# Filler matmuls on the tensor engine around the layer-norm steps (`pe_norm`, new `pe_fill`)

A Trainium2 kernel in raw Bass, reviewed for correctness before it was run.

## The reference

~~~python
import math, functools
import jax, jax.numpy as jnp
from jax import lax
import numpy as np
D_MODEL = 1024
BATCH = 1
SEQ = 128
DEPTH = 2
DEC_BATCH = 1
DEC_SEQ = 512
PAST_LEN = 128
GRID_W = 64
N_MIXERS = 2
N_ATTN_LAYERS = (DEPTH + 1) // 2
N_SSM_LAYERS = DEPTH // 2
N_HEADS = 16
N_KV_HEADS = 4
HEAD_DIM = 64
Q_WIDTH = N_HEADS * HEAD_DIM
KV_WIDTH = N_KV_HEADS * HEAD_DIM
WINDOW = 128
BLOCK = 128
ROPE_BASE = 10000.0
SSM_WIDTH = D_MODEL
SSM_GROUP = 16
N_GROUPS = SSM_WIDTH // SSM_GROUP
STATE = 64
SSM_CHUNK = 128
D_FF = -(-8 * D_MODEL // (3 * 256)) * 256
DN_ALPHA = (2 * DEPTH) ** 0.25
DN_BETA = (8 * DEPTH) ** -0.25
LN_EPS = 1e-5
NEG_INF = -1e30
kernel_name = "hybrid_swa_s5_diffusion_step"
def layer_norm(x, g, b):
    xf = x.astype(jnp.float32)
    mu = jnp.mean(xf, -1, keepdims=True)
    var = jnp.mean(jnp.square(xf - mu), -1, keepdims=True)
    return ((xf - mu) * lax.rsqrt(var + LN_EPS) * g + b).astype(x.dtype)
def ada_params(cvec, w, b):
    m = (jax.nn.silu(cvec) @ w + b).reshape(cvec.shape[0], 6, 1, D_MODEL)
    return [m[:, i] for i in range(6)]
def modulate(x, shift, scale):
    return x * (1 + scale) + shift
def swiglu(h, w1, w3, w2):
    return (jax.nn.silu(h @ w1) * (h @ w3)) @ w2
def trunk_layer(x, mods, mixer, ln_g, ln_b, w1, w3, w2):
    sh1, sc1, g1, sh2, sc2, g2 = mods
    out, extra = mixer(modulate(x, sh1, sc1))
    x = layer_norm(DN_ALPHA * x + g1 * out, ln_g[0], ln_b[0])
    x = layer_norm(DN_ALPHA * x + g2 * swiglu(modulate(x, sh2, sc2), w1, w3, w2), ln_g[1], ln_b[1])
    return x, extra
def split_qkv(h, w):
    n, t, _ = h.shape
    qkv = h @ w
    q = qkv[..., :Q_WIDTH].reshape(n, t, N_HEADS, HEAD_DIM)
    k = qkv[..., Q_WIDTH:Q_WIDTH + KV_WIDTH].reshape(n, t, N_KV_HEADS, HEAD_DIM)
    v = qkv[..., Q_WIDTH + KV_WIDTH:].reshape(n, t, N_KV_HEADS, HEAD_DIM)
    return q, k, v
def sink_softmax(s, sink):
    m = jnp.maximum(jnp.max(s, -1, keepdims=True), sink)
    p = jnp.exp(s - m)
    return p / (jnp.sum(p, -1, keepdims=True) + jnp.exp(sink - m))
def axial_rope_angles(t):
    n_rows = t // GRID_W
    row = jnp.repeat(jnp.arange(n_rows, dtype=jnp.float32), GRID_W)
    col = (jnp.arange(t) % GRID_W).astype(jnp.float32)
    nfreq = HEAD_DIM // 4
    inv = jnp.power(ROPE_BASE, -jnp.arange(nfreq, dtype=jnp.float32) / nfreq)
    return row[:, None] * inv, col[:, None] * inv
def rotate_half(x, ang):
    x1, x2 = jnp.split(x, 2, -1)
    c = jnp.cos(ang)[None, :, None, :].astype(x.dtype)
    s = jnp.sin(ang)[None, :, None, :].astype(x.dtype)
    return jnp.concatenate([x1 * c - x2 * s, x1 * s + x2 * c], -1)
def apply_axial_rope(x, ang_row, ang_col):
    xr, xc = jnp.split(x, 2, -1)
    return jnp.concatenate([rotate_half(xr, ang_row), rotate_half(xc, ang_col)], -1)
def context_attention(q, k, v, sink):
    n, L = q.shape[:2]
    g = N_HEADS // N_KV_HEADS
    qb = q.reshape(n, L // BLOCK, BLOCK, N_KV_HEADS, g, HEAD_DIM).swapaxes(0, 1)
    sink_b = sink.astype(jnp.float32).reshape(1, N_KV_HEADS, g, 1, 1)
    scale = HEAD_DIM ** -0.5
    def one_block(qj):
        s = jnp.einsum('nqkgd,nskd->nkgqs', qj, k, preferred_element_type=jnp.float32) * scale
        p = sink_softmax(s, sink_b).astype(v.dtype)
        return jnp.einsum('nkgqs,nskd->nqkgd', p, v)
    o = lax.map(one_block, qb)
    return o.swapaxes(0, 1).reshape(n, L, Q_WIDTH)
def latent_attention(q_rot, q_plain, k_rot, v, k_ctx, v_ctx, sink):
    n, t = q_rot.shape[:2]
    g = N_HEADS // N_KV_HEADS
    L = k_ctx.shape[1]
    kp = jnp.pad(k_rot, ((0, 0), (BLOCK, BLOCK), (0, 0), (0, 0)))
    vp = jnp.pad(v, ((0, 0), (BLOCK, BLOCK), (0, 0), (0, 0)))
    sink_b = sink.astype(jnp.float32).reshape(1, N_KV_HEADS, g, 1, 1)
    scale = HEAD_DIM ** -0.5
    q_offs = jnp.arange(BLOCK)
    k_offs = jnp.arange(3 * BLOCK) - BLOCK
    def one_block(j):
        start = j * BLOCK
        qr = lax.dynamic_slice_in_dim(q_rot, start, BLOCK, axis=1).reshape(n, BLOCK, N_KV_HEADS, g, HEAD_DIM)
        qp = lax.dynamic_slice_in_dim(q_plain, start, BLOCK, axis=1).reshape(n, BLOCK, N_KV_HEADS, g, HEAD_DIM)
        kj = lax.dynamic_slice_in_dim(kp, start, 3 * BLOCK, axis=1)
        vj = lax.dynamic_slice_in_dim(vp, start, 3 * BLOCK, axis=1)
        qpos = start + q_offs
        kpos = start + k_offs
        valid = (kpos[None, :] >= 0) & (kpos[None, :] < t) & (jnp.abs(qpos[:, None] - kpos[None, :]) <= WINDOW)
        s_loc = jnp.einsum('nqkgd,nskd->nkgqs', qr, kj, preferred_element_type=jnp.float32) * scale
        s_loc = jnp.where(valid, s_loc, NEG_INF)
        s_ctx = jnp.einsum('nqkgd,nskd->nkgqs', qp, k_ctx, preferred_element_type=jnp.float32) * scale
        p = sink_softmax(jnp.concatenate([s_ctx, s_loc], -1), sink_b).astype(v.dtype)
        return (jnp.einsum('nkgqs,nskd->nqkgd', p[..., :L], v_ctx)
                + jnp.einsum('nkgqs,nskd->nqkgd', p[..., L:], vj))
    o = lax.map(one_block, jnp.arange(t // BLOCK))
    return o.swapaxes(0, 1).reshape(n, t, Q_WIDTH)
def ctx_attn_mixer(h, w_qkv_a, w_o_a, sink_a):
    q, k, v = split_qkv(h, w_qkv_a)
    return context_attention(q, k, v, sink_a) @ w_o_a, (k, v)
def lat_attn_mixer(h, k_ctx, v_ctx, ang_row, ang_col, w_qkv_a, w_o_a, sink_a):
    q, k, v = split_qkv(h, w_qkv_a)
    o = latent_attention(apply_axial_rope(q, ang_row, ang_col), q,
                         apply_axial_rope(k, ang_row, ang_col), v, k_ctx, v_ctx, sink_a)
    return o @ w_o_a, None
def s5_discretise(lam_re, lam_im, log_dt, b_re, b_im):
    lam_re = lam_re.astype(jnp.float32)
    lam_im = lam_im.astype(jnp.float32)
    dt = jnp.exp(log_dt.astype(jnp.float32))[:, None]
    mag = jnp.exp(lam_re * dt)
    a_re = mag * jnp.cos(lam_im * dt)
    a_im = mag * jnp.sin(lam_im * dt)
    den = lam_re ** 2 + lam_im ** 2
    nr, ni = a_re - 1.0, a_im
    coef_re = ((nr * lam_re + ni * lam_im) / den)[..., None]
    coef_im = ((ni * lam_re - nr * lam_im) / den)[..., None]
    b_re = b_re.astype(jnp.float32)
    b_im = b_im.astype(jnp.float32)
    bb_re = coef_re * b_re - coef_im * b_im
    bb_im = coef_re * b_im + coef_im * b_re
    return a_re, a_im, bb_re, bb_im
def complex_linear_combine(e1, e2):
    a1r, a1i, b1r, b1i = e1
    a2r, a2i, b2r, b2i = e2
    return (a2r * a1r - a2i * a1i, a2r * a1i + a2i * a1r,
            a2r * b1r - a2i * b1i + b2r, a2r * b1i + a2i * b1r + b2i)
def s5_direction(u, h0_re, h0_im, lam_re, lam_im, log_dt, b_re, b_im, c_re, c_im, reverse):
    a_re, a_im, bb_re, bb_im = s5_discretise(lam_re, lam_im, log_dt, b_re, b_im)
    c_re = c_re.astype(jnp.float32)
    c_im = c_im.astype(jnp.float32)
    n, t = u.shape[:2]
    if reverse:
        u = jnp.flip(u, 1)
    uc = u.reshape(n, t // SSM_CHUNK, SSM_CHUNK, N_GROUPS, SSM_GROUP).swapaxes(0, 1)
    a_r = jnp.broadcast_to(a_re[None, None], (SSM_CHUNK, 1, N_GROUPS, STATE))
    a_i = jnp.broadcast_to(a_im[None, None], (SSM_CHUNK, 1, N_GROUPS, STATE))
    def chunk(carry, u_blk):
        hr, hi = carry
        bu_r = jnp.einsum('ncgm,gpm->cngp', u_blk, bb_re)
        bu_i = jnp.einsum('ncgm,gpm->cngp', u_blk, bb_im)
        bu_r = bu_r.at[0].add(a_re * hr - a_im * hi)
        bu_i = bu_i.at[0].add(a_re * hi + a_im * hr)
        _, _, sr, si = lax.associative_scan(complex_linear_combine, (a_r, a_i, bu_r, bu_i), axis=0)
        y = jnp.einsum('cngp,gmp->ncgm', sr, c_re) - jnp.einsum('cngp,gmp->ncgm', si, c_im)
        return (sr[-1], si[-1]), y
    (hr, hi), ys = lax.scan(chunk, (h0_re.astype(jnp.float32), h0_im.astype(jnp.float32)), uc)
    y = ys.swapaxes(0, 1).reshape(n, t, N_GROUPS, SSM_GROUP)
    if reverse:
        y = jnp.flip(y, 1)
    return y, hr, hi
def s5_mixer(h, h0_re, h0_im, w_in, lam_re, lam_im, log_dt, b_re, b_im, c_re, c_im, d_skip, w_glu, w_out):
    n, t, _ = h.shape
    u = (h @ w_in).astype(jnp.float32).reshape(n, t, N_GROUPS, SSM_GROUP)
    y_f, hfr, hfi = s5_direction(u, h0_re[:, 0], h0_im[:, 0], lam_re[0], lam_im[0], log_dt[0],
                                 b_re[0], b_im[0], c_re[0], c_im[0], False)
    y_b, hbr, hbi = s5_direction(u, h0_re[:, 1], h0_im[:, 1], lam_re[1], lam_im[1], log_dt[1],
                                 b_re[1], b_im[1], c_re[1], c_im[1], True)
    y = y_f + y_b + d_skip.astype(jnp.float32).reshape(N_GROUPS, SSM_GROUP) * u
    y = jax.nn.gelu(y.reshape(n, t, SSM_WIDTH)).astype(h.dtype)
    val, gate = jnp.split(y @ w_glu, 2, -1)
    out = (val * jax.nn.sigmoid(gate)) @ w_out
    return out, (jnp.stack([hfr, hbr], 1), jnp.stack([hfi, hbi], 1))
def setup_inputs(seed: int = 0) -> dict:
    key = jax.random.key(seed)
    ks = jax.random.split(key, 32)
    f32 = jnp.float32
    def nrm(k, shape, std):
        return std * jax.random.normal(k, shape, f32)
    n_idx = jnp.arange(STATE, dtype=f32)
    lam_shape = (N_SSM_LAYERS, 2, N_GROUPS, STATE)
    return {
        "x_prompt": nrm(ks[0], (BATCH, SEQ, D_MODEL), 1.0),
        "x_sample": nrm(ks[1], (DEC_BATCH, DEC_SEQ, D_MODEL), 1.0),
        "cache_k": nrm(ks[2], (DEC_BATCH, N_ATTN_LAYERS, PAST_LEN, N_KV_HEADS, HEAD_DIM), 1.0),
        "cache_v": nrm(ks[3], (DEC_BATCH, N_ATTN_LAYERS, PAST_LEN, N_KV_HEADS, HEAD_DIM), 1.0),
        "state_ssm_re": nrm(ks[4], (DEC_BATCH, N_SSM_LAYERS, 2, N_GROUPS, STATE), 0.3),
        "state_ssm_im": nrm(ks[5], (DEC_BATCH, N_SSM_LAYERS, 2, N_GROUPS, STATE), 0.3),
        "c": nrm(ks[6], (DEC_BATCH, D_MODEL), 1.0),
        "c_ctx": nrm(ks[7], (D_MODEL,), 1.0),
        "w_ada": nrm(ks[8], (DEPTH, D_MODEL, 6 * D_MODEL), 0.5 * D_MODEL ** -0.5),
        "b_ada": nrm(ks[9], (DEPTH, 6 * D_MODEL), 0.02),
        "ln_g": 1.0 + nrm(ks[10], (DEPTH, 2, D_MODEL), 0.02),
        "ln_b": nrm(ks[11], (DEPTH, 2, D_MODEL), 0.02),
        "w_qkv": nrm(ks[12], (N_ATTN_LAYERS, D_MODEL, Q_WIDTH + 2 * KV_WIDTH), D_MODEL ** -0.5),
        "w_o": nrm(ks[13], (N_ATTN_LAYERS, Q_WIDTH, D_MODEL), DN_BETA * Q_WIDTH ** -0.5),
        "attn_sink": nrm(ks[14], (N_ATTN_LAYERS, N_HEADS), 0.5),
        "ssm_w_in": nrm(ks[15], (N_SSM_LAYERS, D_MODEL, SSM_WIDTH), D_MODEL ** -0.5),
        "ssm_lam_re": -0.5 + nrm(ks[16], lam_shape, 0.01),
        "ssm_lam_im": math.pi * n_idx + nrm(ks[17], lam_shape, 0.01),
        "ssm_log_dt": jax.random.uniform(ks[18], (N_SSM_LAYERS, 2, N_GROUPS), f32,
                                         minval=math.log(1e-3), maxval=math.log(1e-1)),
        "ssm_b_re": nrm(ks[19], (N_SSM_LAYERS, 2, N_GROUPS, STATE, SSM_GROUP), (2 * SSM_GROUP) ** -0.5),
        "ssm_b_im": nrm(ks[20], (N_SSM_LAYERS, 2, N_GROUPS, STATE, SSM_GROUP), (2 * SSM_GROUP) ** -0.5),
        "ssm_c_re": nrm(ks[21], (N_SSM_LAYERS, 2, N_GROUPS, SSM_GROUP, STATE), STATE ** -0.5),
        "ssm_c_im": nrm(ks[22], (N_SSM_LAYERS, 2, N_GROUPS, SSM_GROUP, STATE), STATE ** -0.5),
        "ssm_d": nrm(ks[23], (N_SSM_LAYERS, SSM_WIDTH), 1.0),
        "ssm_w_glu": nrm(ks[24], (N_SSM_LAYERS, SSM_WIDTH, 2 * SSM_WIDTH), SSM_WIDTH ** -0.5),
        "ssm_w_out": nrm(ks[25], (N_SSM_LAYERS, SSM_WIDTH, D_MODEL), DN_BETA * SSM_WIDTH ** -0.5),
        "ffn_w1": nrm(ks[26], (DEPTH, D_MODEL, D_FF), D_MODEL ** -0.5),
        "ffn_w3": nrm(ks[27], (DEPTH, D_MODEL, D_FF), D_MODEL ** -0.5),
        "ffn_w2": nrm(ks[28], (DEPTH, D_FF, D_MODEL), DN_BETA * D_FF ** -0.5),
    }
def reference(x_prompt, x_sample, cache_k, cache_v, state_ssm_re, state_ssm_im, c, c_ctx,
              w_ada, b_ada, ln_g, ln_b, w_qkv, w_o, attn_sink,
              ssm_w_in, ssm_lam_re, ssm_lam_im, ssm_log_dt, ssm_b_re, ssm_b_im,
              ssm_c_re, ssm_c_im, ssm_d, ssm_w_glu, ssm_w_out,
              ffn_w1, ffn_w3, ffn_w2):
    def ssm_params(s):
        return (ssm_w_in[s], ssm_lam_re[s], ssm_lam_im[s], ssm_log_dt[s], ssm_b_re[s], ssm_b_im[s],
                ssm_c_re[s], ssm_c_im[s], ssm_d[s], ssm_w_glu[s], ssm_w_out[s])
    y = x_prompt
    zeros_state = jnp.zeros((x_prompt.shape[0], 2, N_GROUPS, STATE), jnp.float32)
    new_k, new_v, new_sr, new_si = [], [], [], []
    for l in range(DEPTH):
        mods = ada_params(c_ctx[None, :], w_ada[l], b_ada[l])
        if l % N_MIXERS == 0:
            a = l // N_MIXERS
            mixer = functools.partial(ctx_attn_mixer, w_qkv_a=w_qkv[a], w_o_a=w_o[a], sink_a=attn_sink[a])
        else:
            s = l // N_MIXERS
            mixer = functools.partial(s5_mixer, h0_re=zeros_state, h0_im=zeros_state,
                                      **dict(zip(('w_in', 'lam_re', 'lam_im', 'log_dt', 'b_re', 'b_im',
                                                  'c_re', 'c_im', 'd_skip', 'w_glu', 'w_out'), ssm_params(s))))
        y, extra = trunk_layer(y, mods, mixer, ln_g[l], ln_b[l], ffn_w1[l], ffn_w3[l], ffn_w2[l])
        if l % N_MIXERS == 0:
            new_k.append(extra[0])
            new_v.append(extra[1])
        else:
            new_sr.append(extra[0])
            new_si.append(extra[1])
    y_prompt = y
    z = x_sample
    ang_row, ang_col = axial_rope_angles(x_sample.shape[1])
    for l in range(DEPTH):
        mods = ada_params(c, w_ada[l], b_ada[l])
        if l % N_MIXERS == 0:
            a = l // N_MIXERS
            mixer = functools.partial(lat_attn_mixer, k_ctx=cache_k[:, a], v_ctx=cache_v[:, a],
                                      ang_row=ang_row, ang_col=ang_col,
                                      w_qkv_a=w_qkv[a], w_o_a=w_o[a], sink_a=attn_sink[a])
        else:
            s = l // N_MIXERS
            mixer = functools.partial(s5_mixer, h0_re=state_ssm_re[:, s], h0_im=state_ssm_im[:, s],
                                      **dict(zip(('w_in', 'lam_re', 'lam_im', 'log_dt', 'b_re', 'b_im',
                                                  'c_re', 'c_im', 'd_skip', 'w_glu', 'w_out'), ssm_params(s))))
        z, _ = trunk_layer(z, mods, mixer, ln_g[l], ln_b[l], ffn_w1[l], ffn_w3[l], ffn_w2[l])
    y_sample = z
    new_cache_k = jnp.stack(new_k, axis=1)
    new_cache_v = jnp.stack(new_v, axis=1)
    new_state_re = jnp.stack(new_sr, axis=1)
    new_state_im = jnp.stack(new_si, axis=1)
    return (y_prompt, y_sample, new_cache_k, new_cache_v, new_state_re, new_state_im)
_drawn_inputs = setup_inputs
def setup_inputs(seed=0):
    import zlib
    import numpy as np
    out = dict(_drawn_inputs(seed))
    spreads = {}
    factors = {'cache_k': 8.0,
     'cache_v': 8.0,
     'state_ssm_re': 7.498,
     'state_ssm_im': 7.562,
     'attn_sink': 45.435,
     'ssm_lam_re': 19.71,
     'ssm_c_re': 6.615,
     'ssm_c_im': 6.737}
    for name, (base, spread) in spreads.items():
        noise = np.random.default_rng([zlib.crc32(name.encode()), seed]).standard_normal(out[name].shape)
        drawn = base * np.exp(spread * noise) if base else spread * noise
        out[name] = __import__('jax').numpy.asarray(drawn.astype(out[name].dtype))
    for name, factor in factors.items():
        out[name] = (out[name] * factor).astype(out[name].dtype)
    return out
~~~

## The kernel before

This version passed the check below.

Parts that the change does not touch are left out, as marked.

~~~python
from contextlib import ExitStack, nullcontext
import numpy as np
import concourse.bass as bass
from concourse import mybir
ACT = mybir.ActivationFunctionType
ALU = mybir.AluOpType
F32 = mybir.dt.float32
F32R = mybir.dt.float32r
P = 128
D = 1024
KT = D // P
CTX = 128
LAT = 512
TOK = CTX + LAT
HALF = TOK // 2
FF = 2816
HEADS = 16
KV_HEADS = 4
HD = 64
GROUPS = 64
GCH = 16
STATE = 64
CHUNK = 8
NCHUNK = TOK // CHUNK
CCH = CTX // CHUNK
LCH = LAT // CHUNK
ALPHA = 4.0 ** 0.25
LN_EPS = 1e-5
SCALE = HD ** -0.5
NEG = -1e30
SLOTS = 4
MODQ = 6 * KT
QUAD = P // SLOTS
PHASES = [(0, 8), (8, 8), (16, 6)]
assert sum(_n for _, _n in PHASES) * P == FF
STAGES = [("qkv", 12), ("wo", 8)]
# ... lines 37 to 41 left out
BASE, COUNT = {}, {}
# ... lines 43 to 46 left out
PANELS = _at
ADA = 2 * MODQ
ADA_FIRST, ADA_SECOND = 2 * KT, MODQ + 2 * KT
ADA_SECOND_AT, ADA_THIRD_AT = BASE["wo"] + SLOTS, BASE["glu"] + SLOTS
ADA_APART = ADA_FIRST - SLOTS
# ... lines 52 to 58 left out
ITEMS = GROUPS // 4
ITEM_AT = {("up00", 3): 0, ("up00", 4): 1, ("up00", 5): 2, ("up00", 6): 3, ("down00", 0): 4,
           ("up01", 0): 5, ("up01", 2): 6, ("up01", 3): 7, ("up01", 4): 8, ("up01", 5): 9, ("up01", 6): 10,
           ("down01", 0): 11, ("up02", 0): 12, ("up02", 2): 13, ("up02", 3): 14, ("up02", 4): 15}
KERNELS_AFTER = {("up00", 2): 0, ("up00", 3): 1, ("up00", 4): 2, ("up00", 5): 3, ("up00", 6): 4, ("down00", 0): 5,
                 ("up01", 1): 6, ("up01", 2): 7, ("up01", 3): 8, ("up01", 4): 9, ("up01", 5): 10, ("up01", 6): 11,
                 ("down01", 0): 12, ("up02", 1): 13, ("up02", 2): 14, ("up02", 3): 15}
UNROLLED = ("up00", "up01", "up02", "down00", "down01")
SUMS_AFTER = {("up00", 4): 0, ("up00", 5): 1, ("up00", 6): 2, ("up00", 7): 3, ("down00", 0): 4, ("up01", 0): 5,
# ... lines 68 to 101 left out
def hybrid_step(nc, I, O):
    ctx = ExitStack()
    with ctx:
        def psum(name, shape):
            return ctx.enter_context(nc.psum_tensor(name, shape, F32))
        def sem(name):
            return ctx.enter_context(nc.semaphore(name))
# ... lines 109 to 119 left out
        X = sb("X", [P, KT, TOK])
        RAW = sb("RAW", [P, SLOTS, KT, P])
        WH = sb("WH", [P, SLOTS, KT, P], F32R)
        WL = sb("WL", [P, SLOTS, KT, P], F32R)
        IDENT = sb("IDENT", [P, P])
        MEANW = sb("MEANW", [P, P])
        ONE = sb("ONE", [P, 2])
        PV1 = sb("PV1", [P, P])
        PV2 = sb("PV2", [P, 56])
        MODS = sb("MODS", [P, 2, MODQ, 2])
        SC = sb("SC", [P, KT, QUAD])
        SUMS = sb("SUMS", [P, GCH])
        FOLD = sb("FOLD", [P, KT, 2])
        NS = sb("NS", [P, 6, 5])
        rows_at = top[0]
        ROWS = sb("ROWS", [P, SLOTS * P])
        mt_at = top[0]
        MT = sb("MT", [P, 2, 2, P])
        XH = sb("XH", [P, KT, TOK], F32R)
        xl_at = top[0]
        XL = sb("XL", [P, KT, TOK], F32R)
        AR, AI = sb("AR", [P, 2, GROUPS]), sb("AI", [P, 2, GROUPS])
# ... lines 142 to 163 left out
        ADA_BUF = [RAW[:, :].rearrange("p u k m -> p u (k m)").rearrange("p u (k n) -> p u k n", k=2),
# ... lines 165 to 211 left out
        LAM_DMAS, SSM_DMAS = 6, 12
# ... lines 213 to 224 left out
        BT_BUF = [BT[:, 0], BT[:, 1], BTX[:, 0], BTX[:, 1], BTX[:, 2]]
# ... lines 226 to 228 left out
        B_SCR = nc.dram_tensor("b_scratch", (ITEMS, P, 8 * P), F32, kind="Internal").ap()
        C_SCR = nc.dram_tensor("c_scratch", (ITEMS, P, 8 * P), F32, kind="Internal").ap()
        M_SCR = nc.dram_tensor("m_scratch", (2, 2, SLOTS, MODQ * P), F32, kind="Internal").ap()
        K_SCR = nc.dram_tensor("k_scratch", (GROUPS, 2 * GCH, 15 * GCH), F32, kind="Internal").ap()
        U_SCR = nc.dram_tensor("u_scratch", (D, TOK), F32, kind="Internal").ap()
# ... lines 234 to 237 left out
        PS = psum("PS", [P, 8, 512])
        PSF = PS[:, :, :].rearrange("p b n -> p (b n)")
# ... lines 240 to 247 left out
        pe_done = sem("pe_done")
        psum_free = sem("psum_free")
        silu_done = sem("silu_done")
        hid_hi = sem("hid_hi")
# ... lines 252 to 288 left out
        ATTN_DMAS = 5
# ... lines 290 to 345 left out
        def load_first_ada(sp):
            w = I["w_ada"][0].rearrange("(u k p) n -> u p k n", p=P, u=SLOTS)
            for group in range(GROUPS_IN[0]):
                for u in range(SLOTS):
                    sp.dma_start(ADA_BUF[group][:, u], w[u][:, :, SLOTS * P * group:SLOTS * P * group + SLOTS * P]
                                 ).then_inc(raw_in[u] if group == 0 else ada_in[group - 1], 64)
        def load_ada(sp, first, count, dense=None):
            layer, col = divmod(first, MODQ)
            w = I["w_ada"][layer].rearrange("(u k p) n -> u p k n", p=P, u=SLOTS)
# ... lines 355 to 364 left out
            if dense is None:
                with sp.Fori(0, count // SLOTS) as i:
                    body(i)
            else:
                body(0, peeled=True)
                with sp.Fori(1, count // SLOTS) as i:
                    body(i)
        def split_hi(n, u, ada, first=False):
# ... lines 373 to 379 left out
        def stage_loop(eng, name, body):
# ... lines 381 to 384 left out
            elif BASE[name] + COUNT[name] == PANELS:
                with loop(eng, trips - 1) as i:
                    body(i, False)
                body(trips - 1, True)
            else:
                with loop(eng, trips) as i:
                    body(i, False)
        item_in = {}
        norm_after = [BASE["wo"] + 8, BASE["down02"] + 8, BASE["wout"] + 8, BASE["down12"] + 8]
        def pe_stage(pe, name, moving_h, moving_l, kt=KT, ready=None, count=0, paced=False):
            base = BASE[name]
            held = max(kt - 2, 0)
            normed = base + COUNT[name] in norm_after
            def tile(u, k):
                for w, m, start, stop in ((WH, moving_h, k == 0, False), (WH, moving_l, False, False),
                                          (WL, moving_h, False, k == kt - 1)):
                    for h in range(2):
                        ins = nc.tensor.matmul(PS[:, 2 * u + h, 0:HALF], w[:, u, k, :],
                                               m[:, k, HALF * h:HALF * h + HALF], start=start, stop=stop)
                return ins
            def split_panel(n):
                if not isinstance(n, int) or n >= SLOTS:
                    pe.wait_ge(psum_free, n - SLOTS + 1)
                if item_in:
                    item = item_in.pop((n - base) % SLOTS, None)
# ... lines 410 to 414 left out
            if paced:
                for u in range(SLOTS):
                    split_panel(base + u)
                for k in range(held):
                    pe.wait_ge(ready, count + k + 1)
                    for u in range(SLOTS):
                        tile(u, k)
            else:
                for u in range(2):
                    split_panel(base + u)
                    for k in range(held):
                        if u == 0:
                            pe.wait_ge(ready, count + k + 1)
                        tile(u, k)
                    if u == 0 and (name, 0) in ITEM_AT:
                        pe.wait_ge(psum_free, base)
                        pe_item(pe, ITEM_AT[name, 0], 4)
                        item_in[2] = item_in[3] = ITEM_AT[name, 0]
            for u in range(SLOTS):
# ... lines 434 to 436 left out
                for k in range(0 if whole else held, kt):
                    if u == 0:
                        pe.wait_ge(ready, count + k + 1)
                    ins = tile(u, k)
                ins.then_inc(pe_done, 1)
            def turn(i):
                for u in range(SLOTS):
                    if normed and u == 2:
                        pe.wait_ge(ln_pivot, norm_after.index(base + 8) + 1)
                    split_panel(base + SLOTS * (i + 1) + u)
                    for k in range(kt):
                        ins = tile(u, k)
                        if normed and u == 0 and k == kt // 2:
                            pe_pivot(pe, norm_after.index(base + 8))
                    ins.then_inc(pe_done, 1)
                    if isinstance(i, int) and name == "wo" and u < 3:
                        pe_ssm_start(pe, u)
                    if isinstance(i, int) and u % 2 == 0:
                        pair = 2 * i + u // 2 + 1
                        if pair and (name, pair) in ITEM_AT:
                            pe.wait_ge(psum_free, base + 2 * pair + 2)
                            pe_item(pe, ITEM_AT[name, pair], 4 * (pair % 2))
                            item_in[2 * (pair % 2)] = item_in[2 * (pair % 2) + 1] = ITEM_AT[name, pair]
            if name in UNROLLED:
                for i in range(COUNT[name] // SLOTS - 1):
                    turn(i)
            else:
                with loop(pe, COUNT[name] // SLOTS - 1) as i:
                    turn(i)
        def pe_ada(pe, group, bank):
            a = SLOTS * group
            before = 0 if a < ADA_FIRST else ADA_SECOND_AT if a < ADA_SECOND else ADA_THIRD_AT
            if group:
                pe.wait_ge(rows_read, group)
            for k in range(2):
                for u in range(SLOTS):
                    if k == 0 and 0 < group < GROUPS_IN[0]:
                        pe.wait_ge(ada_in[group - 1], 64 * SLOTS)
                    elif k == 0:
                        pe.wait_ge(raw_in[u], 64 * (group + 1) + 16 * before - (16 * ADA_APART if group else 0))
                    ins = nc.tensor.matmul(PS[QUAD * u:QUAD * u + QUAD, bank, :], SC[:, 2 * u + k, :],
                                           ADA_BUF[group if group < GROUPS_IN[0] else 0][:, u, k],
                                           start=(k == 0), stop=(k == 1))
                    if k == 1:
                        ins.then_inc(ada_done, 1)
        ADA_PARTS = [(0, 0, 2, 3, 0), (0, 2, 6, 7, 0), (1, 0, 2, 7, P), (1, 2, 6, 7, 0)]
        GROUPS_IN = [4, 12, 16, 24]
        def act_rows(group, bank):
            a = nc.scalar
            a.wait_ge(ada_done, SLOTS * group + SLOTS)
            if group > GROUPS_IN[0]:
                a.wait_ge(rows_out, 32 * (group - GROUPS_IN[0]))
            elif group:
                a.wait_ge(rows_t, group)
            a.activation(ROWS[:, :], PS[:, bank, :], ACT.Copy).then_inc(rows_read, 1)
        def pool_ada(part):
            g = nc.gpsimd
            layer, first, end, bank, c0 = ADA_PARTS[part]
            for group in range(GROUPS_IN[part - 1], GROUPS_IN[part]):
                g.wait_ge(rows_read, group + 1)
                at = SLOTS * P * group - MODQ * P * layer
                for s in range(2):
                    g.dma_start(M_SCR[layer, s][:, at:at + SLOTS * P], ROWS[s:P:QUAD, :]).then_inc(rows_out, 16)
            g.wait_ge(rows_out, 32 * (GROUPS_IN[part] - GROUPS_IN[0]))
            if part == 3:
                g.wait_ge(mods_ps, 2)
            n = (end - first) * KT
            for s in range(2):
                for u in range(SLOTS):
                    row = (2 * u + s) * n
                    g.dma_start(MT[row % P:row % P + n, part % 2, row // P], M_SCR[layer, s, u].rearrange("(q p) -> q p", p=P)
                                [first * KT:end * KT, :]).then_inc(mt_in, 16)
        def pe_first_mods(pe):
            def columns(group):
                pe.wait_ge(rows_read, group + 1)
                for q in range(SLOTS):
                    c = 2 * (SLOTS * group + q)
                    ins = nc.tensor.matmul(PS[:, 2, c:c + 2], ROWS[:, P * q:P * q + P], SUMS[:, 0:2],
                                           start=True, stop=True)
                ins.then_inc(rows_t, 1)
            for group in range(GROUPS_IN[0]):
                pe_ada(pe, group, 3)
                if group:
                    columns(group - 1)
            columns(GROUPS_IN[0] - 1)
        def pe_mods(pe, part):
            layer, first, end, bank, c0 = ADA_PARTS[part]
            n = 2 * (end - first) * KT
            pe.wait_ge(mt_in, 16 * 2 * SLOTS * part)
            pe.wait_ge(rows_read, GROUPS_IN[max(part, 2)])
            folds = [(half, c) for half in range(n // 32) for c in range(0, P, n)]
            for half, c in folds:
                ins = nc.tensor.matmul(PS[:, bank, c0:c0 + n], MT[:, part % 2, half, :], IDENT[:, c:c + n],
                                       start=((half, c) == folds[0]), stop=((half, c) == folds[-1]))
            ins.then_inc(mods_ps, 1)
        def pe_ffn(pe, layer, r):
            for ph, (_first, n) in enumerate(PHASES):
                up, down = f"up{layer}{ph}", f"down{layer}{ph}"
                pe_stage(pe, up, XH, XL, ready=xl_ready, count=r * KT, paced=ph == 0)
                pe_stage(pe, down, HH, HL, n, ready=hid_lo, count=PAIRS_BEFORE[up])
        def pe_pivot(pe, q):
            pe.wait_ge(ln_sum, 2 * q + 1)
            for h in range(2):
                ins = nc.tensor.matmul(PS[:, 4 + h, 0:HALF], MEANW[:, :], ACC[:, HALF * h:HALF * h + HALF],
                                       start=True, stop=True)
            ins.then_inc(ln_mean, 1)
        def pe_norm(pe, q):
            if q == 0:
                pe.wait_ge(ssm_a, 7)
            bank = 0 if q < 3 else 6
            pe.wait_ge(ln_sum, 2 * q + 2)
            for b in range(5):
                ins = nc.tensor.matmul(PS[:, bank, b:b + 1], ACC[:, P * b:P * b + P], MEANW[:, 0:1], start=True, stop=True)
            ins.then_inc(ln_mean, 1)
            pe.wait_ge(ln_sqsum, 7 * q + 7)
            for b in range(5):
                ins = nc.tensor.matmul(PS[:, bank + 1, b:b + 1], squares(q)[:, 2, P * b:P * b + P], MEANW[:, 0:1], start=True, stop=True)
            ins.then_inc(ln_ms, 1)
            if q == 3:
                return
            for row, at, ready in ((0, 1024, ln_s), (3, 2048, ln_rs)):
                pe.wait_ge(ready, q + 1)
                for b in range(5):
                    ins = nc.tensor.matmul(PSF[:, at + P * b:at + P * b + P], NS[:, row, b:b + 1].to_broadcast([P, P]), IDENT[:, :],
                                           start=True, stop=True)
                ins.then_inc(ln_wide, 1)
            pe.wait_ge(ln_m, 2 * q + 2)
        def squares(q):
            return SQB if q else SQA
        vchain = Chain(nc.vector, dve_chain)
        v_link = vchain.link
        def act_gated(name, func):
            base = BASE[name]
            def body(i, last):
                for c in range(2):
                    n = base + SLOTS * i + 2 * c
                    nc.scalar.wait_ge(pe_done, n + 1)
                    nc.scalar.activation(by_half(GT[:, c, :]), halves(4 * c), func).then_inc(silu_done, 1)
                    if not last:
                        split_hi(n + SLOTS, 2 * c, ada=ada_before(name))
                        split_hi(n + SLOTS + 1, 2 * c + 1, ada=ada_before(name))
                    nc.scalar.wait_ge(psum_free, n + 2)
                    nc.scalar.activation(HH[:, bass.ds(2 * i + c, 1), :].rearrange("p a t -> p (a t)"),
                                         HT[:, c, :], ACT.Copy).then_inc(hid_hi, 1)
                    if name in UNROLLED:
                        act_after_pair(name, 2 * i + c)
            stage_loop(nc.scalar, name, body)
        def dve_gated(name, pairs_before):
            base = BASE[name]
            def body(i, last):
                for c in range(2):
                    n = base + SLOTS * i + 2 * c
                    pair = pairs_before + 2 * i + c
                    nc.vector.wait_ge(silu_done, pair + 1)
                    nc.vector.wait_ge(pe_done, n + 2)
                    if pairs_before:
                        nc.vector.wait_ge(hid_lo, pair - 1)
                    nc.vector.tensor_tensor(by_half(HT[:, c, :]), halves(4 * c + 2), by_half(GT[:, c, :]),
                                            ALU.mult).then_inc(psum_free, 2)
                    if not last:
                        split_lo(n + SLOTS, 2 * c)
                        split_lo(n + SLOTS + 1, 2 * c + 1)
                    nc.vector.wait_ge(hid_hi, pair + 1)
                    one = bass.ds(2 * i + c, 1)
                    nc.vector.tensor_tensor(HL[:, one, :].rearrange("p a t -> p (a t)"), HT[:, c, :],
                                            HH[:, one, :].rearrange("p a t -> p (a t)").bitcast(F32),
                                            ALU.subtract).then_inc(hid_lo, 1)
                    if name in UNROLLED:
                        dve_after_pair(name, 2 * i + c)
            stage_loop(nc.vector, name, body)
        def act_split_only(name):
            base = BASE[name]
            def body(i, last):
                for u in range(SLOTS):
                    if not last:
                        split_hi(base + SLOTS * i + u + SLOTS, u, ada=ada_before(name))
                if name in ("down00", "down01") and i == 0:
                    store_kernels(SUMS_AFTER[name, 0])
            stage_loop(nc.scalar, name, body)
        def act_split_norm(name, q):
            a = nc.scalar
            base = BASE[name]
            more = base + COUNT[name] < PANELS
            def split(u):
                if more:
                    split_hi(base + SLOTS + u + SLOTS, u, ada=ada_before(name))
            def square(k):
                if k < 4:
                    a.wait_ge(ln_cent, KT * q + k + 1)
                else:
                    a.wait_ge(psum_free, base + k + 1)
                if k >= 3:
                    a.wait_ge(ln_sqsum, 7 * q + k - 2)
                a.activation(squares(q)[:, k % 2 if k else 2, :], X[:, k, :], ACT.Square).then_inc(ln_sq, 1)
            for u in range(SLOTS):
                split_hi(base + u + SLOTS, u, ada=ada_before(name))
            a.wait_ge(memset_done, 3)
            a.activation(ONE[:, 1:2], ONE[:, 0:1], ACT.Sqrt)
            if q == 0:
                a.wait_ge(kv_out, 32)
            for k in range(3):
                square(k)
            split(0)
            square(3)
            square(4)
            split(1)
            square(5)
            if q == 0:
                act_ssm_start(0)
            split(2)
            square(6)
            if q == 0:
                act_ssm_start(1)
            split(3)
            square(7)
        def stream_parts(permuted):
            if not permuted:
                return [(0, 0, slice(0, CTX), slice(0, CTX)), (1, 0, slice(CTX, HALF), slice(CTX, HALF)),
                        (1, 1, slice(0, HALF), slice(HALF, TOK))]
            return [(s, h, cs, h) for h in range(2) for s, cs in ((0, slice(0, CCH)), (1, slice(CCH, NCHUNK)))]
        def dve_residual(name, layer, gate):
            base = BASE[name]
            v = nc.vector
            def body(i, last):
                for u in range(SLOTS):
                    n = base + SLOTS * i + u
                    nc.vector.wait_ge(pe_done, n + 1)
                    tile = X[:, bass.ds(SLOTS * i + u, 1), :].rearrange("p a t -> p (a t)")
                    col = MODS[:, layer, bass.ds(gate * KT + SLOTS * i + u, 1), :].rearrange("p a s -> p (a s)")
                    for s, b, cols, where in stream_parts(layer == 1):
# ... lines 667 to 671 left out
                        ins = nc.vector.scalar_tensor_tensor(out=dst, in0=src, scalar=col[:, s:s + 1], in1=dst,
                                                             op0=ALU.mult, op1=ALU.add)
                    ins.then_inc(psum_free, 1)
                    if not last:
                        split_lo(n + SLOTS, u)
# ... lines 677 to 680 left out
        def dve_residual_norm(name, layer, gate, q):
# ... lines 682 to 684 left out
            def residual(k):
                v.wait_ge(pe_done, base + k + 1)
                col = MODS[:, layer, gate * KT + k, :]
                for s, b, cols, where in stream_parts(layer == 1):
# ... lines 689 to 693 left out
                    ins = v.scalar_tensor_tensor(out=dst, in0=src, scalar=col[:, s:s + 1], in1=dst, op0=ALU.mult, op1=ALU.add)
                ins.then_inc(psum_free, 1)
            def add_to_sum(k):
                v.wait_ge(psum_free, base + k + 1)
                return v.tensor_tensor(ACC[:, :], ACC[:, :], X[:, k, :], ALU.add)
            def center(k):
                v.wait_ge(psum_free, base + min(k, 3) + 1)
                v.tensor_tensor(X[:, k, :], X[:, k, :], PIVOT[:, :], ALU.subtract).then_inc(ln_cent, 1)
            def add_square(k):
# ... lines 703 to 709 left out
            for k in range(SLOTS):
                residual(k)
                if k == 0:
                    v.wait_ge(psum_free, base + 1)
                    v_link(v.tensor_copy(ACC[:, :], X[:, 0, :]))
                elif k < 3:
# ... lines 716 to 749 left out
        def dve_store(name, dest):
            base = BASE[name]
            def body(i, last):
                for u in range(SLOTS):
                    n = base + SLOTS * i + u
                    nc.vector.wait_ge(pe_done, n + 1)
                    nc.vector.tensor_copy(by_half(dest[:, bass.ds(SLOTS * i + u, 1), :].rearrange("p a t -> p (a t)")),
                                          halves(2 * u)).then_inc(psum_free, 1)
                    if not last:
                        split_lo(n + SLOTS, u)
            stage_loop(nc.vector, name, body)
        def dve_store_inputs():
            v = nc.vector
            for m in range(KT):
                n = BASE["win"] + m
                v.wait_ge(pe_done, n + 1)
                if m >= SLOTS:
                    v.wait_ge(u_out[(m - SLOTS) // 2], 16 * 2)
                v.tensor_copy(by_half(UT[:, m % SLOTS, :]), halves(2 * (m % SLOTS))).then_inc(psum_free, 1)
                split_lo(n + SLOTS, m % SLOTS)
        def dve_mods(part):
# ... lines 771 to 797 left out
        def dve_norm(q):
# ... lines 799 to 805 left out
            if q < 3:
                split_lo(norm_after[q] + 2, 2)
            v.wait_ge(ln_ms, q + 1)
            v.scalar_tensor_tensor(out=s(2), in0=PS[:, bank + 1, 0:5], scalar=LN_EPS / ALPHA ** 2, in1=s(1),
# ... lines 810 to 815 left out
            if q < 3:
                split_lo(norm_after[q] + 3, 3)
                v.wait_ge(ln_m, 2 * q + 1)
                dve_norm_center(q, 0)
# ... lines 820 to 933 left out
        STEPS = [(block, B, pair) for block in (None, 0, 1, 2, 3) for B in range(2) for pair in range(2)]
        HEADS_OF = [(j, h) for j in range(2) for h in range(2)]
        ADA_STEPS = list(range(4, 16))
# ... lines 937 to 941 left out
        def pe_attention_start(pe):
            pe.wait_ge(psum_free, qkv_end)
            pe.wait_ge(attn_in, 16 * ATTN_DMAS)
            t = lambda bank, col, src: nc.tensor.transpose(PS[:, bank, P * col:P * col + P], src, IDENT[:, :])
            for bank in range(2):
                for b in range(2):
# ... lines 948 to 969 left out
        SWAP_HALVES = [(p + 16) % 32 for p in range(32)]
# ... lines 971 to 976 left out
        def dve_attention_start():
            v = nc.vector
            v.wait_ge(psum_free, qkv_end)
            v.wait_ge(attn_in, 16 * ATTN_DMAS)
            v.wait_ge(sink_in, 16)
# ... lines 982 to 1077 left out
        def pe_scores(pe, t):
# ... lines 1079 to 1082 left out
            for j in range(2):
                for h in range(2):
# ... lines 1085 to 1087 left out
                    keys = QKVT[rows, 8 + B, 0:CTX] if block is None else KCT[rows, B, :]
                    ins = nc.tensor.matmul(PS[:, 2 * j + h, 0:P], queries(block, B)[rows, 2 * pair + j, :], keys,
                                           start=True, stop=True)
                    if block is None:
                        ins.then_inc(att_s, 1)
                for h in range(2 if block is not None else 0):
                    rows = slice(HD * h, HD * h + HD)
                    first = P * first_key(block)
                    nc.tensor.matmul(PS[:, 2 * j + h, P:P * kt], QR[rows, (t // 2) % 2, 2 * pair + j, :],
                                     KR[rows, B, first:first + P * (kt - 1)], start=True, stop=True).then_inc(att_s, 1)
        def pe_attention(pe):
            pe.wait_ge(att_kv, 5)
            pe_scores(pe, 0)
            for t, (block, B, pair) in enumerate(STEPS):
# ... lines 1102 to 1104 left out
                for j in range(4):
# ... lines 1106 to 1108 left out
                    for k in range(kt):
                        ins = nc.tensor.transpose(PS[:, 4 + j % 2, P * k:P * k + P],
                                                  S[:, 4 * (t % 2) + j, P * k:P * k + P], IDENT[:, :])
                    ins.then_inc(att_tr, 1)
                if t in ADA_STEPS:
# ... lines 1114 to 1117 left out
                for k in range(kt):
                    val = VN[:, 0, :] if block is None else CV[:, :] if k == 0 else VN[:, first_key(block) + k, :]
                    for h in range(2):
                        c0 = P * B + HD * h
                        ins = nc.tensor.matmul(pv_out()[HD * h:HD * h + HD], val[:, c0:c0 + HD],
                                               PT[:, k, 2 * h:2 * h + 2, :].rearrange("p j q -> p (j q)"),
                                               start=(k == 0), stop=(k == kt - 1))
                ins.then_inc(att_pv, 1)
        NB = GROUPS // 8
        FWD, BWD = slice(0, STATE), slice(STATE, P)
# ... lines 1128 to 1155 left out
        TWO_PI = (6.28125, 0.0019350051879882812, 3.0199161e-07)
        ROUND = 12582912.0
# ... lines 1158 to 1259 left out
        def pe_ssm_start(pe, u):
            if u == 1:
                pe.wait_ge(psum_free, BASE["wo"] + 5)
                pe.wait_ge(ssm_v, 3)
                for r in range(6):
                    ins = nc.tensor.transpose(PS[:, 0, GROUPS * r:GROUPS * r + GROUPS], GM[:, r].rearrange("g d p -> g (d p)"),
                                              IDENT[0:GROUPS, 0:GROUPS])
                ins.then_inc(ssm_t, 1)
            if u >= 2:
                pe.wait_ge(psum_free, BASE["wo"] + (8 if u == 3 else 4 + u))
                first = 6 if u == 3 else 2
                pe.wait_ge(ssm_in, 16 * SSM_DMAS)
                for n in range(2):
                    for T in range(4):
                        ins = nc.tensor.transpose(PS[:, first + n, P * T:P * T + P], CT[:, u - 2, 4 * n + T, :], IDENT[:, :])
                    ins.then_inc(ssm_t, 1)
        def dve_kernels(b):
# ... lines 1277 to 1322 left out
        def pe_item(pe, b, bank):
            pe.wait_ge(g_ready, b + 1)
            for r in range(2):
                for s in range(4):
                    for d, rows in enumerate((BWD, FWD)):
                        ins = nc.tensor.matmul(PS[32 * s:32 * s + GCH, bank + d, 0:P], BB[rows, r, 4 * b + s, :],
                                               G[rows, b % 2, r, s, 1:9, :].rearrange("p k n -> p (k n)"),
                                               start=(r == 0), stop=(r == 1))
            ins.then_inc(kern_ps, 1)
            pe.wait_ge(bp_ready, b + 1)
            for n in range(2):
                for s in range(2):
                    for r in range(2):
                        ins = nc.tensor.transpose(PS[:, bank + 2 + n, P * (2 * s + r):P * (2 * s + r) + P],
                                                  BP[:, 2 * n + s, r, :], IDENT[:, :])
                ins.then_inc(bt_ps, 1)
        def act_item(b, bank):
# ... lines 1340 to 1385 left out
        def pool_ssm(g):
# ... lines 1387 to 1389 left out
            for m in range(KT):
                g.wait_ge(psum_free, BASE["win"] + m + 1)
                g.dma_start(U_SCR[P * m:P * m + P, :], UT[:, m % SLOTS, :]).then_inc(u_out[m // 2], 16)
                if m % 2:
# ... lines 1394 to 1400 left out
        POOL_TOEP = 3
# ... lines 1402 to 1417 left out
        def pe_ssm(pe):
            pe.wait_ge(psum_free, BASE["win"] + KT)
            for T in range(NB):
                pe.wait_ge(u_in[T // 2], 16 * CHUNK)
# ... lines 1422 to 1425 left out
                for g in range(8):
                    for r in range(2):
                        c0 = 256 * (g % 2) + P * r
                        ins = nc.tensor.matmul(PS[:, 4 * (T % 2) + g // 2, c0:c0 + NCHUNK], BT_BUF[T % 5][:, g, r, :],
                                               U8[:, 8 * T + g, :], start=True, stop=True)
                ins.then_inc(inc_ps, 1)
            pe.wait_ge(inc_a, 2 * NB)
# ... lines 1433 to 1435 left out
            for T in range(NB + 1):
                if T < NB:
# ... lines 1438 to 1444 left out
                    for g in range(8):
                        out = PS[0:NCHUNK, 2 * (T % 2) + g // 4, P * (g % 4):P * (g % 4) + P]
                        nc.tensor.matmul(out, U8[:, 8 * T + g, :], TOEP[:, T % 2, g, :], start=True, stop=False)
                        for r in range(2):
                            ins = nc.tensor.matmul(out, ENT[:, T % 4, r, g, :], CPL[:, T % 2, g // 4, r, g % 4, :], start=False, stop=(r == 1))
                    ins.then_inc(y_ps, 1)
                if T:
# ... lines 1452 to 1460 left out
                    for t in range(CHUNK):
                        ins = nc.tensor.transpose(PS[:, 4 + 2 * (b % 2) + t // 4, NCHUNK * (t % 4):NCHUNK * (t % 4) + NCHUNK],
                                                  YC[:, t, :], IDENT[0:NCHUNK, 0:NCHUNK])
                    ins.then_inc(yt_ps, 1)
            pe.wait_ge(y_ready, NB)
            for r in range(2):
                ins = nc.tensor.transpose(PS[0:GROUPS, 0, P * r:P * r + P], FINS[:, r, :], IDENT[:, :])
            ins.then_inc(fin_ps, 1)
        def scan_inputs(engine, T, parts, done):
# ... lines 1470 to 1522 left out
        def dve_ssm():
# ... lines 1524 to 1553 left out
            UN = 16
# ... lines 1555 to 1592 left out
        def pe_out(pe):
            def turn_tokens(k, b):
                return nc.tensor.transpose(PS[:, 2 * (b % 4) + k // 4, P * (k % 4):P * (k % 4) + P],
                                           X[:, k, P * b:P * b + P], IDENT[:, :])
            pe.wait_ge(psum_free, norm_after[3] - 1)
            pe.wait_ge(ln_cent, 4 * KT)
            for k in range(KT - 1):
                for b in range(3):
                    turn_tokens(k, b)
            pe.wait_ge(psum_free, norm_after[3])
            for b in range(3):
                turn_tokens(KT - 1, b).then_inc(out_t, 1)
# ... lines 1605 to 1615 left out
        def _(sp):
# ... lines 1617 to 1622 left out
            for t, r, src in rows:
                sp.dma_start(SV[r:r + src.shape[0], t, :], src).then_inc(small_in, 16)
            sp.dma_start(IDENT[:, :], I["k_ident"]).then_inc(const_in, 16)
            load_first_ada(sp)
            load_turn(sp, "qkv", 0, after_ada=SLOTS)
# ... lines 1628 to 1646 left out
        def _(a):
# ... lines 1648 to 1661 left out
            for u in range(SLOTS):
                split_hi(u, u, first=True, ada=ada_before("qkv"))
            for k in range(KT):
                act_high(0, k)
# ... lines 1666 to 1698 left out
        def _(v):
# ... lines 1700 to 1702 left out
            v.wait_ge(const_in, 16)
            v.tensor_reduce(SUMS[:, :], IDENT[:, :].rearrange("p (u s) -> p s u", u=SLOTS)[:, 0:GCH, :],
                            mybir.AxisListType.X, ALU.add).then_inc(sums_ready, 1)
            v.wait_ge(pv_ready, 2)
# ... lines 1707 to 1746 left out
        def _(g):
# ... lines 1748 to 1757 left out
            g.wait_ge(fin_out, 32)
            g.wait_ge(psum_free, BASE["wout"] + 8)
            g.dma_start(GAIN[:, :], I["ln_g"].rearrange("l i n -> (l i) n")[3:4, :].to_broadcast([P, D])).then_inc(gains_in, 16)
            g.dma_start(OFFSET[:, :], I["ln_b"].rearrange("l i n -> (l i) n")[3:4, :].to_broadcast([P, D])).then_inc(gains_in, 16)
        @block.tensor
        def _(pe):
            pe.wait_ge(small_in, 96)
            pe.wait_ge(const_in, 16)
            nc.tensor.transpose(PS[:, 0, 0:P], SV[:, 0, :], IDENT[:, :])
            nc.tensor.transpose(PS[:, 1, 0:56], SV[0:56, 1, :], IDENT[0:56, 0:56]).then_inc(sv_t, 1)
            pe.wait_ge(x_in, 80)
            for k in range(KT):
                if k >= 2:
                    pe.wait_ge(x_ready, k - 1)
                for b in range(5):
                    ins = nc.tensor.transpose(PSF[:, XBANK(k) * 512 + P * b:XBANK(k) * 512 + P * b + P],
                                              XN[:, b, P * k:P * k + P], IDENT[:, :])
                ins.then_inc(x_t, 1)
            pe.wait_ge(x_ready, KT)
            pe.wait_ge(silu_c, 1)
            pe.wait_ge(sums_ready, 1)
            pe_first_mods(pe)
            pe_stage(pe, "qkv", XH, XL, ready=xl_ready, paced=True)
            pe_attention_start(pe)
            pe_attention(pe)
# ... lines 1783 to 1791 left out
            pe_norm(pe, 1)
            pe_stage(pe, "win", XH, XL, ready=xl_ready, count=2 * KT, paced=True)
            pe_ssm(pe)
            pe_stage(pe, "glu", XH, XL, ready=gelu_lo, paced=True)
            pe_stage(pe, "wout", HH, HL, ready=hid_lo, count=PAIRS_BEFORE["glu"])
            pe_norm(pe, 2)
            pe_ffn(pe, 1, 3)
            pe_out(pe)
OUTPUTS = {"y_prompt": (1, CTX, D), "y_sample": (1, LAT, D), "new_k": (1, 1, CTX, KV_HEADS, HD),
           "new_v": (1, 1, CTX, KV_HEADS, HD), "new_re": (1, 1, 2, GROUPS, STATE), "new_im": (1, 1, 2, GROUPS, STATE)}
def kernel(**inputs):
# ... lines 1803 to 1807 left out
    handles = {n: nc.dram_tensor("in_" + n, a.shape, mybir.dt.from_np(a.dtype), kind="ExternalInput").ap()
               for n, a in arrays.items()}
    outs = {n: nc.dram_tensor("out_" + n, s, F32, kind="ExternalOutput").ap() for n, s in OUTPUTS.items()}
# ... lines 1811 to 1814 left out
~~~

## The change

The change keeps the tensor engine busy while it waits in the layer-norm steps, so that its activity-gated clock does not fall back to half rate before the next matmul stage. A helper `pe_fill` multiplies the identity by itself into a part of PSUM bank 0 that the norm does not read. It runs 12 times at the start of `pe_norm` for the first three norms, once the residual has read panel 4 of the stage out of bank 0. It runs 16 more times after the broadcasts of the norm's row values, before the wait on `ln_m`.

~~~diff
--- before.py
+++ after.py
@@ -539,9 +539,15 @@
             for h in range(2):
                 ins = nc.tensor.matmul(PS[:, 4 + h, 0:HALF], MEANW[:, :], ACC[:, HALF * h:HALF * h + HALF],
                                        start=True, stop=True)
             ins.then_inc(ln_mean, 1)
+        def pe_fill(pe, count):
+            for _ in range(count):
+                nc.tensor.matmul(PS[:, 0, P:2 * P], IDENT[:, :], IDENT[:, :], start=True, stop=True)
         def pe_norm(pe, q):
+            if q < 3:
+                pe.wait_ge(psum_free, norm_after[q] - 3)
+                pe_fill(pe, 12)
             if q == 0:
                 pe.wait_ge(ssm_a, 7)
             bank = 0 if q < 3 else 6
             pe.wait_ge(ln_sum, 2 * q + 2)
@@ -559,8 +565,9 @@
                 for b in range(5):
                     ins = nc.tensor.matmul(PSF[:, at + P * b:at + P * b + P], NS[:, row, b:b + 1].to_broadcast([P, P]), IDENT[:, :],
                                            start=True, stop=True)
                 ins.then_inc(ln_wide, 1)
+            pe_fill(pe, 16)
             pe.wait_ge(ln_m, 2 * q + 2)
         def squares(q):
             return SQB if q else SQA
         vchain = Chain(nc.vector, dve_chain)
~~~

## The check

The check is the build for the chip, then a run in the instruction-level simulator with its race detector on. The run must end, and the outputs must be finite and agree with the reference within bounds. The ways it can end:

A. it passes
B. a data race: two accesses to the same memory (SBUF, PSUM or DRAM) that nothing orders, a PSUM bank conflict among them
C. a semaphore race: a wait that different increments can meet, or an increment or clear that is not ordered with a wait and can change what the wait sees
D. deadlock or hang: instructions wait on each other for ever, whether the build finds the cycle, the simulator stops, or the run times out
E. NaN or inf turns up in an output or on the way
F. wrong values: finite, but they differ from the reference by more than the check allows
G. a read of memory that was never written or still holds another tile's data, or an access out of bounds
H. the build refuses the kernel: no space, an operand or instruction that the hardware rules do not allow, or a check of the builder such as low-precision accumulation
I. the chip stops the program with an error

## The review, before the run

The new work is fp32 matmuls from `IDENT` into `PS[:, 0, P:2 * P]`, which is bank 0, columns 128 to 255, all partitions. Nothing reads the result. The question is whether anything else in that bank is still live at the two places.

**First fill, q = 0 (highest risk).** The guard is `pe.wait_ge(psum_free, norm_after[q] - 3)`, which is `BASE["wo"] + 5`. That proves the residual has read panel 4 (u = 0, banks 0 and 1).

The "wo" stage has a second tenant in bank 0. After panel 5, `pe_ssm_start(pe, 1)` waits for the same `BASE["wo"] + 5`. It then writes six transposes to `PS[:, 0, GROUPS * r:GROUPS * r + GROUPS]`, columns 0 to 383, and raises `ssm_t`. The fill covers r = 2 and r = 3 of these six.

The new wait is already met when the transposes are issued, so it says nothing about their reader. Of `psum_free`, `pe_ssm_start(pe, 2)` adds only `BASE["wo"] + 6`.

The wait that appears to protect this data is `if q == 0: pe.wait_ge(ssm_a, 7)`. It used to be the first line of `pe_norm`; now the 12 matmuls stand in front of it. On ScalarE, `act_ssm_start(0)` comes after `square(5)` and `act_ssm_start(1)` after `square(6)`. Neither is ordered before the fill by a DVE increment of `psum_free`.

The tensor engine can therefore overwrite columns 128 to 255 while ScalarE has yet to read them, or is reading the same bank. PSUM accesses collide per bank and 32-partition quadrant (the Trainium skill, "PSUM — Partial Sum Buffer"), so different columns would not help either. A happens-before detector reports this whatever the timing. If it did not, discretised SSM parameters would become pieces of an identity matrix.

One escape exists. The reader could be VectorE, finishing before its last residual, with a wait for `BASE["wo"] + 8` on the tensor engine ahead of `pe_norm(pe, 0)`. Those lines are not shown. The `ssm_a` guard on exactly this norm argues against it.

**First fill, q = 1 and 2.** The last tenant of bank 0 is panel 4 of "down02" or "wout", and `base + 5` covers its read. The items (`pe_item`, bank 0 or 4) are consumed before later panels overwrite them. `pe_pivot` uses banks 4 and 5, and `pe_mods` uses 7. Safe.

**Second fill.** Bank 0 holds the means in columns 0 to 4, read by VectorE. The tensor engine has waited for `ln_s` and `ln_rs`, which derive from those reads. The broadcasts are at flat offsets 1024 and 2048, banks 2 to 5, so their readers are not touched. For q = 0 the `ssm_a` wait has passed by then. q = 3 returns earlier. Safe.

**Next stage in bank 0.** `tile(0, 0)` starts with `start=True` on the same in-order engine, so the fill leaves nothing behind. No accumulation group is open in bank 0 at either fill: panel 4 has stopped, and the norm's columns are single start/stop matmuls.

**Semaphores.** The fill raises none, so no count shifts. The added wait has a value that the stage always reaches without help from `pe_norm`, because the tensor engine work that residuals 0 to 4 wait for, `pe_pivot` included, is issued before `pe_norm`. No deadlock.

**Operands.** `IDENT` is fp32 [128, 128], loaded under `const_in`, already awaited by this engine and still used in `pe_out`. The output is 128 fp32 columns in one bank. No uninitialised read, and the build has no reason to refuse it.

**Least trust:** `pe_fill(pe, 12)` for q = 0, placed before the `ssm_a` wait.

A 14%, B 77%, C 1%, D 1%, E 1%, F 4%, G 1%, H 1%, I 0%.

Forecast: B.

## The result

The version failed with a data race.

~~~text
PsumBankConflict: PSUM bank conflict (core 0): PE WRITE(PS) and the earlier Activation READ(PS) both use PSUM bank 0, partitions 0-31, and nothing orders them: the earlier instruction is Activation instruction #285 and engine PE is only synchronized with Activation instructions through #279. Two engines may not access one 2048-byte PSUM bank within the same 32-partition quadrant at the same time, reads included and whether or not their bytes overlap (here partitions 0-127 on Activation and 0-127 on PE): the bank is one single-ported RAM per partition and the hardware does not arbitrate. On trn2 the NEFF runs to completion and NRT reports TRAINIUM_NC_ERROR_TYPE_PSUM_COLLISION (NRT_EXEC_COMPLETED_WITH_ERR, code 1004), a colliding read can return corrupted data and a colliding Activation or DVE write is mostly dropped; measured for every pairing of a PE write, an Activation read or write and a DVE read or write in one block, clean across quadrants and across banks. Order the two with a semaphore wait, or put them on different banks. (neuron-cc's scheduler fences such pairs, in a pass concourse does not run; Tile serializes the accesses to each PSUM bank.)
Prior Instruction I-1671 : ACT Activation wait:S[s5_t]>=1 out=[dt.float32@AC_110_set:[[384, 128], [1, 384]]] in=[dt.float32@PS_set:[[4096, 128], [1, 384]], 0, 1, 0] func=ActivationFunctionType.Copy  update:S[s5_a]++1
Current Instruction I-8976 :  PE Matmult wait:S[psum_free]>=17 out=[dt.float32@PS_set+128:[[4096, 128], [1, 128]]] in=[dt.float32@IDENT_53_set:[[128, 128], [1, 128]], dt.float32@IDENT_53_set:[[128, 128], [1, 128]]] start_tensor_calc=True stop_tensor_calc=True tile_size=(128, 128) tile_position=(0, 0) 
~~~

## The repair

A later version passed the same check. Against the failing version:

~~~diff
--- before.py
+++ after.py
@@ -538,23 +538,23 @@
             pe.wait_ge(ln_sum, 2 * q + 1)
             for h in range(2):
                 ins = nc.tensor.matmul(PS[:, 4 + h, 0:HALF], MEANW[:, :], ACC[:, HALF * h:HALF * h + HALF],
                                        start=True, stop=True)
             ins.then_inc(ln_mean, 1)
         def pe_fill(pe, count):
             for _ in range(count):
                 nc.tensor.matmul(PS[:, 0, P:2 * P], IDENT[:, :], IDENT[:, :], start=True, stop=True)
         def pe_norm(pe, q):
+            if q == 0:
+                pe.wait_ge(ssm_a, 7)
             if q < 3:
                 pe.wait_ge(psum_free, norm_after[q] - 3)
                 pe_fill(pe, 12)
-            if q == 0:
-                pe.wait_ge(ssm_a, 7)
             bank = 0 if q < 3 else 6
             pe.wait_ge(ln_sum, 2 * q + 2)
             for b in range(5):
                 ins = nc.tensor.matmul(PS[:, bank, b:b + 1], ACC[:, P * b:P * b + P], MEANW[:, 0:1], start=True, stop=True)
             ins.then_inc(ln_mean, 1)
             pe.wait_ge(ln_sqsum, 7 * q + 7)
             for b in range(5):
                 ins = nc.tensor.matmul(PS[:, bank + 1, b:b + 1], squares(q)[:, 2, P * b:P * b + P], MEANW[:, 0:1], start=True, stop=True)
             ins.then_inc(ln_ms, 1)
~~~

## Which parts matter

Each of these was run through the same check:

- only the part of the repair at lines 547 to 547 (from `if q < 3:`) of the failing version: passed the check
- only the part of the repair at lines 550 to 551 (from `if q == 0:`) of the failing version: failed with a data race, as before

## Why

**The fault.** `pe_fill` writes `PS[:, 0, P:2 * P]`, which is bank 0, columns 128 to 255, on all partitions. In `pe_norm(pe, 0)` the change runs 12 of these matmuls ahead of `pe.wait_ge(ssm_a, 7)`. Within `pe_norm`, only `pe.wait_ge(psum_free, norm_after[q] - 3)` stands in front of them. With the 12 panels of "qkv", `BASE["wo"]` is 12, so `norm_after[0]` is 20 and the wait is for 17. The tool prints the same `psum_free` value on the failing PE instruction.

**The other tenant of bank 0.** During "wo", `pe_ssm_start(pe, 1)` waits for `BASE["wo"] + 5`, also 17. It then writes six transposes of `GROUPS` = 64 columns into bank 0, so columns 0 to 383, and raises `ssm_t`. The prior instruction in the message is a ScalarE Copy that waits for `s5_t` to reach 1, reads 384 columns from the start of `PS`, and raises `s5_a`. The definitions of these semaphores are left out. The width, the bank and the names identify the Copy as the reader of those transposes, with `s5_t` and `s5_a` being `ssm_t` and `ssm_a`.

**Order of events.**
1. PE sees `psum_free` at 17, writes the transposes and raises `ssm_t`.
2. PE finishes the "wo" panels and enters `pe_norm(pe, 0)`.
3. Its new wait for 17 was already met before the transposes of step 1. It shows that the residual has read panel 4; it cannot show that a later write to the same bank has been read.
4. PE issues the fill.
5. Nothing shown before the fill makes PE wait for the Copy. The tool states that PE is synchronised with Activation through #279, while the Copy is #285.

This is more than two engines sharing a bank. The fill's columns are r = 2 and r = 3 of the six transposed blocks, so identity data can replace values not yet read. Moving the fill to columns 384 to 511 would avoid the overwrite but leave the same bank conflict (not run).

**The repair.** It has two parts, and the part runs separate them. Inserting `pe.wait_ge(ssm_a, 7)` before `if q < 3:` passes by itself, with the old wait still standing further down. Deleting the old wait alone fails with a data race as before; that version has no `ssm_a` wait in `pe_norm` at all. The insertion is therefore the repair, and the deletion removes a wait that has become redundant.

It is a cure. The Copy raises its semaphore when it finishes, and PE now issues no fill until that semaphore has reached 7. The cost is that for q = 0 PE no longer fills while it waits for `ssm_a`. Putting the fill in a bank that no other engine is using at that point might keep the overlap, but the lines shown do not establish which bank that is (not run).

The `q < 3` fill for the other norms and the 16 matmuls before `ln_m` are unchanged in the passing version, so they played no part.

**Not settled.** The code that raises `ssm_a` is left out. The runs do not show whether a value below 7 would be enough. No timing is shown, so the benefit of the fill is also open.

## On a chip

Yes, if the fill and the ScalarE read overlap in time: the Trainium skill's page "PSUM — Partial Sum Buffer" says a TensorE write against a ScalarE access to the same bank and quadrant raises a collision error (status 1004), and colliding reads mostly get wrong data. By the code, a fill that ran before the Copy would also replace columns 128 to 255 of the transposed SSM values with identity data, with no collision needed. Whether the timing on a chip brings either about is not shown.

## The review in hindsight

The review named the fault and the letter. The step that decided it was to ask who else used bank 0 after panel 4. It found `pe_ssm_start(pe, 1)` with the same threshold, `BASE["wo"] + 5`, and concluded: "The new wait is already met when the transposes are issued, so it says nothing about their reader."

From there it noticed that the change had put 12 matmuls in front of `pe.wait_ge(ssm_a, 7)`, formerly the first wait of the norm for q = 0.

It placed the reader on ScalarE from the `act_ssm_start` calls in `act_split_norm`, although the body of `act_ssm_start` is left out. The tool's Activation Copy agrees. It also stated that different columns of the bank would not help, which matches the message. It named the first fill for q = 0 as the least trusted place and judged the other fills safe; the repaired version keeps them unchanged and passes.

## What to carry to other kernels

When work is inserted at the head of a routine, read the waits it has been placed in front of: a wait that used to come first may have been guarding the very bank the new work writes. For a scratch write into PSUM, list every tenant of that bank and find the wait that covers each access by another engine; a semaphore value that was already reached before the last write cannot cover that write's reader. A result that nobody reads still occupies its bank, and unused columns give no protection against a collision, because engines conflict per bank and 32-partition quadrant.
